# A change to a kernel

A Trainium2 kernel in raw Bass. Each change is traced through the code before it is run; then its result is given, and at the end why.

## The inputs

From the reference program:

~~~python
D_MODEL = 1024
BATCH = 1
SEQ = 256
DEPTH = 2
HEAD_DIM = 64
ROPE_THETA = 10000.0
NORM_EPS = 1e-6
NEG_INF = -1e30
D_FF = 4 * D_MODEL
Q_BLOCK = 128
MAX_POS_OFFSET = 4096
MLA_HEADS = 8
MLA_Q_RANK = 384
MLA_KV_RANK = 256
MLA_NOPE = 64
MLA_ROPE = 32
MLA_V = 64
DIL_CONFIGS = ((128, 1), (512, 4), (2048, 16))
DIL_GROUPS = len(DIL_CONFIGS)
DIL_HEADS = 4
DIFF_HEADS = 4
DIFF_DIM = 64
MOBA_HEADS = 8
MOBA_BLOCK = 256
MOBA_TOPK = 3
MOBA_Q_CHUNK = 32
N_EVEN = (DEPTH + 1) // 2
N_ODD = DEPTH // 2
EVEN_IN = MLA_Q_RANK + MLA_KV_RANK + MLA_ROPE + 3 * DIL_GROUPS * DIL_HEADS * HEAD_DIM
EVEN_OUT = MLA_HEADS * MLA_V + DIL_HEADS * HEAD_DIM
ODD_IN = 3 * DIFF_HEADS * 2 * DIFF_DIM + 3 * MOBA_HEADS * HEAD_DIM
ODD_OUT = DIFF_HEADS * 2 * DIFF_DIM + MOBA_HEADS * HEAD_DIM
GRID_W = 64
CTX_LEN = 256
N_EVEN_2 = (DEPTH + 1) // 2
N_ODD_2 = DEPTH // 2
C_HYENA = D_MODEL // 2
C_NA = D_MODEL - C_HYENA
NA_HEAD_DIM = 32
NA_HEADS = C_NA // NA_HEAD_DIM
NA_WIN_R = 8
def setup_inputs(seed=0):
    out = dict(first_inputs(seed))
    for name, value in second_inputs(seed + 1).items():
        if name != "x":
            out[name + "_2"] = value
    return out
def setup_inputs(seed=0):
    import zlib
    import numpy as np
    out = dict(_drawn_inputs(seed))
    spreads = {}
    factors = {'mla_q_lat_norm': 3.303,
     'mla_q_norm': 2.969,
     'mla_k_norm': 2.714,
     'dil_q_norm': 4.504,
     'dil_k_norm': 3.349,
     'diff_k_norm': 4.126,
     'moba_q_norm': 3.867,
     'moba_k_norm': 4.651,
     'hy_short_b_2': 2.991,
     'hy_f_freq_2': 4.273,
     'na_rpb_2': 8.479,
     'final_g_2': 8.3,
     'b_router_2': 2.951}
    for name, (base, spread) in spreads.items():
        noise = np.random.default_rng([zlib.crc32(name.encode()), seed]).standard_normal(out[name].shape)
        drawn = base * np.exp(spread * noise) if base else spread * noise
        out[name] = __import__('jax').numpy.asarray(drawn.astype(out[name].dtype))
    for name, factor in factors.items():
        out[name] = (out[name] * factor).astype(out[name].dtype)
    return out
~~~

## The kernel

This version passes the check below. Parts that the changes do not touch are left out, as marked.

~~~python
from collections import Counter
from contextlib import ExitStack, nullcontext
from dataclasses import dataclass
import numpy as np
import concourse.bass as bass
from concourse import mybir
F32 = mybir.dt.float32
F32R = mybir.dt.float32r
BF16 = mybir.dt.bfloat16
I32 = mybir.dt.int32
ALU = mybir.AluOpType
ACT = mybir.ActivationFunctionType
# ... lines 13 to 37 left out
def pack_tables_2():
# ... lines 39 to 60 left out
    fk = []
    for time in (tt, (512 - tt) % 512):
# ... lines 63 to 65 left out
        fk.append(np.concatenate([re, im0, re2], 1))
    out["k_fk"] = np.concatenate(fk, 0).astype(f)
# ... lines 68 to 78 left out
TILES = {"ada": 48, "win0": 6, "uq": 2, "ukv": 2, "out0": 2, "mlp0": 16, "mlp1": 16, "win1": 6, "out2": 2, "win2": 6,
         "out4": 2, "ffn": 17, "out6": 2, "moe": 168, "fk": 1, "fu": 1, "gm": 1, "bias": 2, "cs": 1}
def cut(name, t):
    if name in ("ada", "win0", "win1", "win2"):
        n = t % 12 if name == "ada" else t
# ... lines 84 to 92 left out
    if name == "ffn":
# ... lines 94 to 97 left out
    return {"fk": (0, 4, 0, 640), "fu": (0, 2, 0, 512), "gm": (0, 4, 0, 256), "bias": (0, 2, 2048 * t, 2048),
            "cs": (0, 2, 0, 768)}[name]
def weight(v, name, t):
    if name == "ada":
# ... lines 102 to 107 left out
    if name == "ffn":
# ... lines 109 to 113 left out
    named = {"win0": "even_w_in", "win1": "odd_w_in", "win2": "w_in_2", "out0": "even_w_out", "out2": "odd_w_out",
# ... lines 115 to 117 left out
    return v[{"fk": "k_fk", "fu": "k_fu", "gm": "k_g", "bias": "na_bias", "cs": "k_cs"}[name]]
# ... lines 119 to 155 left out
class Engine:
    def __init__(self, e, own):
        self.e, self.own, self.n, self.c, self.seen = e, own, 0, Counter(), {}
    def wait_ge(self, sem, value):
        if self.seen.get(sem.name, 0) < value:
            self.seen[sem.name] = value
            self.e.wait_ge(sem, value)
# ... lines 163 to 173 left out
class Signals:
# ... lines 175 to 179 left out
    def __getitem__(self, name):
        name = SHARED.get(name, name)
# ... lines 182 to 184 left out
    def sig(self, name, *key, by=1):
        home = SHARED.get(name, name)
# ... lines 187 to 190 left out
    def at(self, name, *key):
        return self[name], self.counted[name, key] if self.counted else 1
# ... lines 193 to 197 left out
class Plan:
# ... lines 199 to 201 left out
        self.sig, self.at, self.land, self.total = self.s.sig, self.s.at, self.s.land, self.s.total
# ... lines 203 to 299 left out
    def tables(self):
        self.accs = {}
        self.ada_of = []
        self.col_at, self.row_at = {}, {}
        cols = rows = 0
        for q in range(48):
            layer, j = q // 12, q % 12
            self.accs[q] = []
            for i in range(2 if layer == 2 and j < 4 else 1):
                self.accs[q].append(len(self.ada_of))
                self.ada_of.append((q, i))
                if j // 2 in (2, 5):
                    rows += 1
                    self.row_at[layer, j] = rows
                else:
                    cols += 1
                    self.col_at[layer, j, i] = cols
        loads = [("ada", q) for q in range(4)]
        for j in range(6):
# ... lines 319 to 331 stand in the diff
        self.load_at = {what: i for i, what in enumerate(loads)}
    def among(self, name, tiles, every, adas):
        adas, out = list(adas), []
        for i, t in enumerate(tiles):
# ... lines 336 to 341 stand in the diff
        return self.ring[i][:, 0:nk * nn].rearrange("p (k n) -> p k n", k=nk)
    def loaded(self, what):
        i = self.load_at[what]
        return self.s[f"ring{i % NSLOT}"], 16 * (i // NSLOT + 1)
    def stages(self):
        sc, xn, XN, HT = self.sc, self.xn, self.XN, self.HT
        self.U = U = v3(sc[:, 0:6144], 2)
        self.KV = KV = v3(sc[:, 6144:8192], 2)
        self.Q = v3(sc[:, 8192:9728], 2)
        self.QT = QT = v3(sc[:, 9728:11776], 8)
        self.KT = KT = v3(sc[:, 11776:13824], 8)
        self.QT2 = QT2 = v3(sc[:, 13824:15360], 6)
        self.KT2 = KT2 = v3(sc[:, 15360:16896], 6)
        self.TMP0 = [sc[:, 16896 + 384 * i:17280 + 384 * i] for i in range(4)]
        self.SQT0 = [sc[:, 18432 + 768 * i:19200 + 768 * i] for i in range(2)]
        self.KF = U[:, :, 672:1440]
        self.SQM = [U[:, i, 0:384] for i in range(2)]
        self.dil = dil = Heads("dil", [U[:, i, 1440:2208] for i in range(2)], [xn[:, 0:1536], sc[:, 18432:19968]],
                               [(0, 1), (2, 3)], [(4, 5)], 1)
        every = self.MASKB.rearrange("p (g s n) -> p g s n", g=3, s=2)[:, :, 1, :]
        for h in range(4):
            pt = v3(dil.PT[h % 2], 6)
            for b in range(2):
# ... lines 365 to 370 left out
                for g in range(3):
                    i = 4 * g + h
                    r0 = 64 * (i % 2)
                    scores.append((QT2[r0:r0 + 64, i // 2, 128 * b:128 * b + 128], KT2[r0:r0 + 64, i // 2, 0:w], w * g, w,
# ... lines 375 to 402 left out
        for h in range(4):
            pt = v3(odd.PT[h % 2], 2)
            for b in range(2):
                w = 128 * (b + 1)
                for m in range(2):
# ... lines 408 to 411 left out
                    odd.job(h, scores, w, [128 * k for k in range(b + 1)] if m else [],
                            pt[:, 0:b + 1, 128 * b:128 * b + 128], kind="second" if m else "first")
            odd.heads.append(Head(h, [U[:, kb, 1024 + 128 * h:1152 + 128 * h] for kb in range(2)], pt, 6 + h % 2,
# ... lines 415 to 510 left out
class Heads:
# ... lines 512 to 515 left out
    def job(self, h, scores, cols, blocks, view, kind="plain"):
        self.jobs.append(Job(h, scores, cols, blocks, view, kind, len(self.turned)))
        if blocks:
            self.turned.append(len(self.jobs) - 1)
            self.of[h] = self.of.get(h, []) + [len(self.jobs) - 1]
# ... lines 521 to 527 left out
    def rows(self, h, per, dv, v, pt, banks, dst, both):
        self.heads.append(Head(len(self.heads), v, pt, banks[(h // per) % len(banks)], self.groups, h % per == 0,
# ... lines 530 to 538 left out
def pool_seed(p, upto):
    while p.pool.c["tile"] < upto:
        q = p.pool.c["tile"]
        p.pool.c["tile"] += 1
        layer, j = q // 12, q % 12
        bias = p.a["ada_b" if layer < 2 else "b_ada_2"][layer % 2:layer % 2 + 1, 512 * j:512 * j + 512]
        for n in p.accs[q]:
            if n >= 4:
                p.pool.wait_ge(*p.at("summed", n - 4))
            p.pool.link(p.pool.e.memset(p.ACC[n % 4], 0.0))
            p.pool.e.dma_start(p.ACC[n % 4][0:1, :], bias).then_inc(*p.land(f"bias{n % 4}"))
def dve_products(p, count, upto):
    e = p.dve.e
    while count and p.dve.c["tile"] < upto:
        q, at = p.dve.c["tile"], p.dve.c["product"]
        accs = p.accs[q]
        k, i = at // len(accs), at % len(accs)
        n = accs[i]
        if at == 0:
            p.dve.wait_ge(*p.loaded(("ada", q)))
            p.dve.wait_ge(*p.at("silu"))
        if k == 0:
            p.dve.wait_ge(p.s[f"bias{n % 4}"], 16 * (n // 4 + 1))
        col = (p.C1 if q < 24 else p.C2) if i == 0 else p.CC
        t = p.tile(("ada", q), 8, 512)
        ins = e.scalar_tensor_tensor(out=p.ACC[n % 4], in0=t[:, k, :], scalar=col[:, k:k + 1], in1=p.ACC[n % 4],
                                     op0=ALU.mult, op1=ALU.add)
        if k == 7:
            ins.then_inc(*p.sig("acc", n))
        elif len(accs) == 1:
            p.dve.link(ins)
        elif i == 1:
            p.dve.link(ins)
        p.dve.c["product"] += 1
        if p.dve.c["product"] == 8 * len(accs):
            p.dve.c["tile"] += 1
            p.dve.c["product"] = 0
        count -= 1
def moved(p, n):
    q, i = p.ada_of[n]
    return ("gate", n) if q % 12 // 2 in (2, 5) else ("col", n)
def pe_sums(p, upto):
    e = p.pe.e
    while p.pe.c["tile"] < upto:
        q = p.pe.c["tile"]
        p.pe.c["tile"] += 1
        for i, n in enumerate(p.accs[q]):
            p.pe.wait_ge(*p.at("acc", n))
            p.pe.wait_ge(*p.at("ones"))
            if n and i == 0:
                p.pe.wait_ge(*p.at(*moved(p, n - 1)))
            b = p.ACC[n % 4]
            if moved(p, n)[0] == "gate":
                e.matmul(p.bank[7], p.ONES, b, start=True, stop=True).then_inc(*p.sig("summed", n))
                continue
            for c in range(4):
                ins = e.matmul(p.bank[7][:, 504 + 4 * i + c:505 + 4 * i + c], b[:, 128 * c:128 * c + 128], p.ONES[:, 0:1],
                               start=True, stop=True)
            ins.then_inc(*p.sig("summed", n))
def dve_columns(p, upto):
    e = p.dve.e
    while p.dve.c["moved"] < upto:
        q = p.dve.c["moved"]
        p.dve.c["moved"] += 1
        layer, j = q // 12, q % 12
        which, half = j // 2, j % 2
        for i, n in enumerate(p.accs[q]):
            if moved(p, n)[0] == "gate":
                continue
            k = {0: 0, 1: 1, 3: 2, 4: 3}[which]
            dst = p.CTXC[k] if i else p.MODC[layer][k]
            out = dst[:, 4 * half:4 * half + 4]
            sums = p.bank[7][:, 504 + 4 * i:508 + 4 * i]
            p.dve.wait_ge(*p.at("summed", p.accs[q][-1]))
            if k % 2:
                w = p.NW[2 * layer + k // 2]
                p.dve.wait_ge(*p.at("vecs"))
                e.scalar_tensor_tensor(out=out, in0=sums, scalar=1.0, in1=w[:, 4 * half:4 * half + 4],
                                       op0=ALU.add, op1=ALU.mult).then_inc(*p.sig("col", n))
            else:
                e.tensor_copy(out, sums).then_inc(*p.sig("col", n))
def act_gates(p, upto):
    while p.act.c["moved"] < upto:
        q = p.act.c["moved"]
        p.act.c["moved"] += 1
        layer, j = q // 12, q % 12
        n = p.accs[q][0]
        if moved(p, n)[0] != "gate":
            continue
        s = 2 * layer + (j // 2 == 5)
        p.act.wait_ge(*p.at("summed", n))
        if s >= 4:
            p.act.wait_ge(*p.at("gated", s - 4, 3))
        p.act.e.copy(p.GROW[s % 4][:, 512 * (j % 2):512 * (j % 2) + 512], p.bank[7]).then_inc(*p.sig("gate", n))
def mod_at(p, layer, which, i=0):
    return moved(p, p.accs[12 * layer + 2 * which + 1][i])
# ... lines 635 to 788 left out
def out_at(p, s, i):
    streams = {1: ("mlp0", 63), 3: ("mlp1", 63), 5: ("ffn", 65)}
# ... lines 791 to 932 left out
def act_exp(p, A, i):
# ... lines 934 to 937 left out
    if k >= 0:
        if A.jobs[k].kind == "first":
# ... lines 940 to 1000 left out
def act_begin(p):
# ... lines 1002 to 1032 left out
    act_gates(p, 4)
def pool_begin(p):
    p.pool.e.memset(p.ROWS, 0.0).then_inc(*p.sig("rows"))
    p.pool.e.memset(p.ONES, 1.0).then_inc(*p.sig("ones"))
    pool_seed(p, 4)
def pe_begin(p):
    p.pe.wait_ge(*p.total("cond"))
    p.pe.e.transpose(p.bank[0][:, 0:24], p.ROWS[0:24, :], p.IDENT[0:24, 0:24]).then_inc(*p.sig("condT"))
    pe_sums(p, 1)
    p.pe.wait_ge(*p.at("posf"))
    p.pe.e.transpose(p.bank[1][:, 0:128], p.ROWS, p.IDENT).then_inc(*p.sig("vecT"))
    pe_sums(p, 4)
def dve_begin(p):
# ... lines 1046 to 1048 left out
    dve_products(p, 16, 4)
    dve_columns(p, 1)
    dve_products(p, 8, 4)
# ... lines 1052 to 1055 left out
    dve_columns(p, 2)
    dve_products(p, 8, 4)
    dve_columns(p, 4)
# ... lines 1059 to 1111 left out
def pe_even(p):
    U, HT = p.U, p.HT
    pe_modulated(p, 0)
    for j in range(6):
        pe_project(p, "u0", "win0", j, U0[j], 8, lambda k, b: HT[:, k, 128 * b:128 * b + 128], lambda k: ht_at(p, 0, k))
        if j:
            pe_sums(p, 4 + j)
    pe_sums(p, 10)
# ... lines 1120 to 1142 left out
    p.pe.wait_ge(*p.at(*moved(p, p.accs[9][0])))
# ... lines 1144 to 1161 left out
    for t in range(2):
        pe_out(p, 0, 6, lambda k, b: HT[:, k, 128 * b:128 * b + 128], ready, t)
        pe_sums(p, 11 + t)
    pe_sums(p, 13)
# ... lines 1166 to 1190 left out
def dve_even(p):
# ... lines 1192 to 1194 left out
    for j in range(6):
# ... lines 1196 to 1200 left out
        dve_products(p, 8, 5 + j)
        if j:
            dve_columns(p, 4 + j)
    dve_columns(p, 10)
# ... lines 1205 to 1218 left out
    for i, one, two, end in steps(p.dil):
        dve_round(p, p.dil, one, two, end)
        if i:
            dve_products(p, 1, 13)
# ... lines 1223 to 1235 left out
    for _, one, two, end in steps(p.mla):
        dve_round(p, p.mla, one, two, end)
        dve_products(p, 1, 13)
    dve_gated(p, 0)
    dve_columns(p, 13)
# ... lines 1241 to 1247 left out
def act_even(p):
# ... lines 1249 to 1252 left out
    for j in range(6):
# ... lines 1254 to 1267 left out
        if j:
            act_gates(p, 4 + j)
    act_gates(p, 10)
# ... lines 1271 to 1309 left out
    act_gates(p, 12)
def pool_even(p):
    e, U = p.pool.e, p.U
    pool_seed(p, 13)
# ... lines 1314 to 1317 left out
                   p.RQ[:, 24 + col + h0:30 + col + h0], name, 1, 64, p.TMP0[2], p.TMP0[3])
    for i, one, two, end in steps(p.dil):
        if one is not None:
            pool_scale(p, p.dil, one)
        for m in range(3 * i, 3 * i + 3):
            if m == 1:
                p.pool.wait_ge(*p.at("putA", "ukv", 3))
                p.pool.wait_ge(*p.at("tp", "dk", 2))
                e.tensor_copy(v3(p.KF[:, 1, :], 8)[:, :, 0:64], v3(p.KV[:, 1, :], 8)[:, :, 0:64])
                e.tensor_copy(v3(p.KF[:, 1, :], 8)[:, :, 64:96], bc(U[:, 1, 640:672], 1, [128, 8, 32])).then_inc(
                    *p.sig("keysG"))
            elif 11 <= m < 19 and (m - 11) % 2 == 1:
                p.pool.wait_ge(*p.at("rstd", "m"))
                mla_rotate(p, p.pool, "G", (m - 11) // 2, 1)
    for _, one, two, end in steps(p.mla):
        if one is not None:
            pool_scale(p, p.mla, one)
    pool_seed(p, 14)
    pool_added(p, 0)
# ... lines 1337 to 1342 stand in the diff
    pe_modulated(p, s)
    for n in range(64):
        if n < 32:
            hi, lo = st.parts(p, n)
            hi, lo = p.r(hi), p.r(lo)
            out = p.bank[4 + n % 3][:, 0:256]
            p.pe.wait_ge(*p.at("lowp", st.tag, n))
            if n >= 3:
                p.pe.wait_ge(*p.at("relu", st.tag, n - 3))
            for k in range(8):
                p.pe.wait_ge(*ht_at(p, s, k))
                ins = three(p, out, (hi[:, k, :], lo[:, k, :]), (p.r(HT[:, k, :]), p.r(HTL[:, k, :])), k == 0, k == 7)
            ins.then_inc(*p.sig("piece", st.tag, n))
        else:
# ... lines 1357 to 1364 stand in the diff
    act_squares(p, s)
    act_norm(p, s)
    act_high(p, st, 0)
    act_modulated(p, s)
    p.act.wait_ge(*p.at("tp", f"n{s}", 3))
    act_high(p, st, 1)
    act_high(p, st, 2)
    for n in range(64):
        act_high(p, st, n + 3)
        if n < 32:
            q, out = p.TBM[n % 4], p.bank[4 + n % 3][:, 0:256]
            p.act.wait_ge(*p.at("piece", st.tag, n))
            if n >= 4:
                p.act.wait_ge(*p.at("hidden", st.tag, n - 4))
# ... lines 1379 to 1386 stand in the diff
    dve_low(p, st, 0)
    dve_modulated(p, s)
    dve_low(p, st, 1)
# ... lines 1390 to 1399 stand in the diff
    s, tag = 1 + 2 * l, f"mlp{l}"
    for n in range(64):
        if n < 32:
            q = p.TBM[n % 4]
            p.pool.wait_ge(*p.at("square", tag, n))
# ... lines 1405 to 1416 stand in the diff
    p.pe.e.matmul(p.bank[7][0:64, 128:384], p.FW[0:33, 0:64], p.FW[0:33, 128:384], start=True, stop=True).then_inc(
        *p.sig("filter", 0))
    pe_modulated(p, 2)
    def turn_heads(i, banks):
        for ev in rotated(p, f"h{i}"):
            p.pe.wait_ge(*ev)
        base = p.BASES[i][0]
        pe_turn(p, f"h{i}", lambda b, c: U[:, b, base + 128 * c:base + 128 * c + 128], 4, banks)
    for j in range(6):
        pe_project(p, "u1", "win1", j, 512, 8, lambda k, b: HT[:, k, 128 * b:128 * b + 128], lambda k: ht_at(p, 2, k))
        if j == 2:
            turn_heads(0, [0, 1])
        if j == 3:
            p.pe.wait_ge(*turn_at(p, "h0", 0))
            p.pe.wait_ge(*turn_at(p, "h0", 1))
            turn_heads(1, [0, 1])
        if j == 0:
            p.pe.wait_ge(*p.at("sine", "f0"))
            p.pe.e.matmul(p.bank[7][0:64, 128:384], p.FW[:, 64:128], p.H1, start=True, stop=True).then_inc(
                *p.sig("filter", 1))
        if j == 5:
# ... lines 1438 to 1445 stand in the diff
    p.pe.wait_ge(*turn_at(p, "h2", 1))
    for i, one, two, end in steps(p.odd):
        if i == 8:
            p.pe.wait_ge(*turn_at(p, "h3", 1))
        if i == 33:
# ... lines 1451 to 1457 stand in the diff
            p.pe.wait_ge(*p.at("onorm"))
            pe_turn(p, "ot", lambda b, c: p.XN[:, b, 128 * c:128 * c + 128], 4, [7])
    ready = lambda k: turn_at(p, "ot", k // 2) if k < 4 else o_at(p, p.odd, k)
# ... lines 1461 to 1467 stand in the diff
    base, name = p.BASES[i]
    c0, c1 = odd_stats(i)
    for b in range(2):
        p.dve.wait_ge(*p.at("hsq", i, b))
        p.dve.e.tensor_reduce(p.SQ[:, c0 + 8 * b:c0 + 8 * b + 8], v3(p.SQT2[b], 8), X_AXIS, ALU.add).then_inc(
            *p.sig("hss", i, b))
    p.dve.wait_ge(*p.at("hss", i, 1))
    dve_rstd(p, f"h{i}", p.SQ[:, c0:c1], p.RQ[:, c0:c1], 64)
    rotate(p, p.dve, "D", f"h{i}", v3(p.U[:, 0, base:base + 512], 8), p.RQ[:, c0:c0 + 8], name, 0, 64,
           p.TMP2[0], p.TMP2[1])
def act_heads(p, i):
    base = p.BASES[i][0]
    u = base // 256
    p.act.wait_ge(*projected(p, "u1", u))
    p.act.wait_ge(*projected(p, "u1", u + 1))
    for b in range(2):
        if i:
            p.act.wait_ge(*p.at("hss", i - 1, b))
        p.act.e.activation(v3(p.SQT2[b], 8), v3(p.U[:, b, base:base + 512], 8), ACT.Square).then_inc(*p.sig("hsq", i, b))
# ... lines 1487 to 1495 left out
    p.dve.wait_ge(*p.at("filter", i))
    p.dve.e.tensor_scalar(p.TA, p.bank[7][0:64, 128:384], p.FB[i][0:64, 0:1], p.FFREQ[0:64, i:i + 1],
                          ALU.add, ALU.mult).then_inc(*p.sig("filtered", i))
    p.dve.wait_ge(*p.at("filtered", i))
    dve_sine(p, f"f{i}", p.TA, p.TN, p.H1, 0)
def dve_odd(p):
    e, U = p.dve.e, p.U
    dve_norm(p, 2)
    dve_modulated(p, 2)
    p.dve.wait_ge(*p.at("shortT"))
    e.tensor_copy(p.VC2, p.bank[7][:, 0:64]).then_inc(*p.sig("shorts"))
    dve_filter(p, 0)
    dve_rope_table(p, "diff_q_norm", 0.125)
    dve_rope_table(p, "diff_k_norm")
    dve_rope_table(p, "moba_q_norm", 0.125)
    dve_rope_table(p, "moba_k_norm")
    for j in range(6):
        dve_put(p, "u1", 2 * j, U[:, 0, 512 * j:512 * j + 512], 512)
# ... lines 1514 to 1520 stand in the diff
            dve_turn(p, "h0", p.AT[0], 4, [0, 1])
            dve_heads(p, 1)
        if j == 3:
            dve_turn(p, "h1", p.AT[1], 4, [0, 1])
        if j == 4:
            dve_heads(p, 2)
# ... lines 1527 to 1534 stand in the diff
    e.tensor_reduce(LAM[:, 0:1], LV[:, 0:64], X_AXIS, ALU.add)
    p.dve.link(e.tensor_tensor(LV[:, 128:192], LV[:, 128:192], LV[:, 192:256], ALU.mult))
    e.tensor_reduce(LAM[:, 1:2], LV[:, 128:192], X_AXIS, ALU.add).then_inc(*p.sig("lamsum"))
    p.dve.wait_ge(*p.at("lamexp"))
    p.dve.link(e.tensor_tensor(LAM[:, 2:3], LAM[:, 1:2], LAM[:, 0:1], ALU.subtract))
    p.dve.link(e.tensor_scalar(LAM[:, 2:3], LAM[:, 2:3], -LAM_INIT, None, ALU.add))
    for i in range(4):
        ins = e.tensor_scalar(p.SUBF[:, i:i + 1], p.SUBLN, 1.0 - LAM_INIT, None, ALU.mult)
# ... lines 1543 to 1549 stand in the diff
            for b in range(2):
                p.dve.wait_ge(*p.at("osq", b))
                e.tensor_reduce(p.SQ[:, 64 + 4 * b:68 + 4 * b], v3(p.SQT2[b], 4), X_AXIS, ALU.add).then_inc(
                    *p.sig("oss", b))
            p.dve.wait_ge(*p.at("oss", 1))
# ... lines 1555 to 1563 stand in the diff
    e.dma_start(p.LV, a["diff_lambda"][0].rearrange("a b -> (a b)").partition_broadcast(128)).then_inc(*p.land("lambda"))
    e.dma_start(p.FW[0:33, 0:64], a["hy_f_w1_2"][0]).then_inc(*p.land("filters_in"))
    e.dma_start(p.FW[:, 64:128], a["hy_f_w2_2"][0]).then_inc(*p.land("filters_in"))
    e.dma_start(p.FW[0:33, 128:384], a["k_feats"]).then_inc(*p.land("filters_in"))
    p.act.wait_ge(*p.at("rows2"))
    e.dma_start(p.ROWS2[0:36, :], a["hy_short_w_2"][0].rearrange("s (k p) -> (s k) p", p=128)).then_inc(
        *p.land("shorts_in"))
    e.dma_start(p.ROWS2[36:48, :], fold(a["hy_short_b_2"][0])).then_inc(*p.land("shorts_in"))
    act_norm(p, 2)
    act_modulated(p, 2)
    act_sine(p, "f0", p.H1, p.H1)
    for j in range(6):
        act_put(p, "u1", 2 * j + 1, U[:, 1, 512 * j:512 * j + 512], 512)
        if j == 0:
            act_sine(p, "f1", p.H1, p.H1)
        if j == 1:
            act_heads(p, 0)
        if j == 2:
            act_turn(p, "h0", p.AT[0], 4, [0, 1])
            act_heads(p, 1)
        if j == 3:
            act_turn(p, "h1", p.AT[1], 4, [0, 1])
        if j == 4:
            act_heads(p, 2)
        if j == 5:
            act_turn(p, "h2", p.AT[2], 4, [0, 1])
# ... lines 1590 to 1596 stand in the diff
            act_turn(p, "h3", p.AT[3], 4, [7])
        if i == 19:
            for g in (2, 3):
                p.act.wait_ge(*o_at(p, p.odd, g))
            for b in range(2):
                e.activation(v3(p.SQT2[b], 4), v3(p.XN[:, b, 0:512], 4), ACT.Square).then_inc(*p.sig("osq", b))
            act_root(p, "o", p.SQ[:, 64:72])
        if i == 27:
            p.act.wait_ge(*p.at("subln"))
            act_turn(p, "ot", p.HT, 4, [7], p.SUBF)
def pool_odd(p):
    e = p.pool.e
    p.pool.wait_ge(*out_at(p, 1, 3))
    e.memset(p.ROWS2, 0.0).then_inc(*p.sig("rows2"))
# ... lines 1611 to 1617 stand in the diff
        if i == 19:
            p.pool.wait_ge(*p.at("rstd", "o"))
            for b in range(2):
# ... lines 1621 to 1629 stand in the diff
    p.pe.wait_ge(*p.total("w3_in"))
    p.pe.wait_ge(*p.at("gated", 3, 3))
    for u in range(8):
        b, o, s_ = u // 4, u // 2 % 2, u % 2
        if u >= 5:
            p.pe.wait_ge(*p.at("windowed", u - 5))
        e.matmul(p.bank[2 + u % 5], p.H1[:, 128 * b:128 * b + 128], p.W3[:, 512 * (2 * o + s_):512 * (2 * o + s_) + 512],
                 start=True, stop=True).then_inc(*p.sig("taps", u))
    for o in range(2):
        p.pe.wait_ge(*p.at("windowed", 7))
        for b in range(2):
            p.pe.wait_ge(*p.at("absolute", o, b))
            for s_ in range(2):
                ins = e.matmul(p.bank[5 + o], p.ONES, p.AB[:, 1024 * b + 512 * s_:1024 * b + 512 * s_ + 512],
                               start=(b == 0 and s_ == 0), stop=(b == 1 and s_ == 1))
        ins.then_inc(*p.sig("abssum", o))
    p.pe.wait_ge(*p.loaded(("fk", 0)))
    fk = p.tile(("fk", 0), 4, 640)
    for u in range(10):
# ... lines 1649 to 1653 left out
        for b in range(2):
            for s_ in range(2):
                ins = e.matmul(p.bank[2 + u % 5], fk[:, 2 * s_ + b, 128 * m:128 * m + 128], p.HR[:, b, o, s_, :],
# ... lines 1657 to 1711 left out
def pe_in2(p):
    e, HT = p.pe.e, p.HT
    for j in range(6):
        t = p.tile(("win2", j), 8, 512)
        p.pe.wait_ge(*p.loaded(("win2", j)))
        for u in range(IN2_U[j], IN2_U[j + 1]):
            ps = p.bank[2 + u % 5]
            if u >= 5:
                p.pe.wait_ge(*in2_at(p, u - 5))
            i = u - IN2_U[j]
            for c in range(2 if j < 3 else 1):
                for k in range(8):
                    if j < 3:
                        p.pe.wait_ge(*ht_at(p, 4, k))
                        ins = e.matmul(ps[:, 256 * c:256 * c + 256], t[:, k, 256 * i + 128 * c:256 * i + 128 * c + 128],
                                       HT[:, k, :], start=(k == 0), stop=(k == 7))
                    else:
                        if i >= 2:
                            p.pe.wait_ge(*turn_at(p, "ctx", k // 2))
                        src = HT if i < 2 else p.HTC
                        ins = e.matmul(ps, src[:, k, 128 * (i % 2):128 * (i % 2) + 128], t[:, k, :],
# ... lines 1733 to 1739 stand in the diff
        if "DA"[u % 2] == side:
            dst, double = banks[u]
            ps = v3(p.bank[2 + u % 5], 2) if double else p.bank[2 + u % 5]
            E.wait_ge(*p.at("in2", u))
            ins = E.e.tensor_copy(dst, ps) if side == "D" else E.e.copy(dst, ps)
            ins.then_inc(*p.sig("in2" + side, u))
def hz_at(p, u):
    return p.at("hzA" if u % 2 else "hzD", u)
def put_hz(p, E, side):
    for u in range(6):
        if "DA"[u % 2] == side:
            b, c4 = u // 3, u % 3
            dst = p.HZ[:, b, 512 * c4:512 * c4 + 512]
            E.wait_ge(*p.at("hzT", u))
            ins = E.e.tensor_copy(dst, p.bank[2 + u % 5]) if side == "D" else E.e.copy(dst, p.bank[2 + u % 5])
            ins.then_inc(*p.sig("hz" + side, u))
def pe_mix(p):
    e, UQ, KVC = p.pe.e, p.UQ, p.KVC
    pe_spectrum(p)
    pe_modulated(p, 4)
    p.pe.wait_ge(*p.at("ctxn"))
    p.pe.wait_ge(*turn_at(p, "n4", 2))
    p.pe.wait_ge(*turn_at(p, "n4", 3))
# ... lines 1763 to 1768 stand in the diff
        ps = p.bank[2 + u % 5]
        if u < 5:
            p.pe.wait_ge(*in2_at(p, 15 - (15 - u) % 5))
        else:
            p.pe.wait_ge(*hz_at(p, u - 5))
        for i in range(4):
            ins = e.transpose(ps[:, 128 * i:128 * i + 128], p.ZC[:, 4 * c4 + i, 128 * b:128 * b + 128], p.IDENT)
        ins.then_inc(*p.sig("hzT", u))
    p.pe.wait_ge(*turn_at(p, "ctx", 2))
    p.pe.wait_ge(*turn_at(p, "ctx", 3))
    pe_turn(p, "ka", lambda b, c: UQ[:, b, 512 + 128 * c:640 + 128 * c], 4, [0, 1])
    p.pe.wait_ge(*turn_at(p, "ka", 0))
    p.pe.wait_ge(*turn_at(p, "ka", 1))
    pe_turn(p, "kc", lambda b, c: KVC[:, b, 128 * c:128 * c + 128], 4, [0, 1])
    p.pe.wait_ge(*turn_at(p, "kc", 0))
    p.pe.wait_ge(*turn_at(p, "kc", 1))
    p.pe.wait_ge(*p.at("qscaled"))
    pe_turn(p, "qa", lambda b, c: UQ[:, b, 128 * c:128 * c + 128], 4, [0, 1])
    p.pe.wait_ge(*turn_at(p, "qa", 0))
# ... lines 1788 to 1794 stand in the diff
            pe_conv(p, i // 4)
    p.pe.wait_ge(*p.at("convolved", 1, 1))
    pe_turn(p, "hy", lambda b, c: p.HZ[:, b, 512 + 128 * c:640 + 128 * c], 4, [0, 1])
# ... lines 1798 to 1804 stand in the diff
    if step < 2:
        c = step
        fu = p.tile(("fu", 0), 2, 512)
        p.pe.wait_ge(*p.loaded(("fu", 0)))
        if o:
            p.pe.wait_ge(*p.at("convolved", 0, 1))
        if step:
            p.pe.wait_ge(*p.at("spectra", o, 0))
        for f, bank in ((c, 6), (2 + c, 7)):
            for b in range(2):
                ins = e.matmul(p.bank[bank], fu[:, b, 128 * f:128 * f + 128], p.HZ[:, b, 0:512],
                               start=(b == 0), stop=(b == 1))
        ins.then_inc(*p.sig("freq", o, c))
    else:
        b = step - 2
        gm = p.tile(("gm", 0), 4, 256)
        p.pe.wait_ge(*p.loaded(("gm", 0)))
        p.pe.wait_ge(*p.at("product", o, 1))
        for f in range(4):
# ... lines 1824 to 1858 left out
        c = step
        p.pool.wait_ge(*p.at("real", o, c))
        e.tensor_tensor(p.YF[c], p.YF[c], p.TM[:, 0, :], ALU.subtract)
        p.pool.wait_ge(*p.at("spectra", o, c))
        e.tensor_tensor(p.YF[2 + c], p.YF[2 + c], p.TM[:, 1, :], ALU.add).then_inc(*p.sig("product", o, c))
def act_mix(p):
    a, e = p.a, p.act.e
    p.act.wait_ge(*out_at(p, 3, 3))
    e.dma_start(p.CX, a["ctx_2"][0].rearrange("(b p) d -> p b d", p=128)).then_inc(*p.land("ctx_in"))
    e.dma_start(p.W3, a["hy_f_w3_2"][0]).then_inc(*p.land("w3_in"))
    act_squares(p, 4)
    e.dma_start(p.WIN, a["k_win"].rearrange("(b p) c -> p b c", p=128)).then_inc(*p.land("win_in"))
    act_norm(p, 4)
    act_spectrum(p)
    act_modulated(p, 4)
    p.act.wait_ge(*p.at("spectrum", 9))
    p.act.wait_ge(*p.at(*mod_at(p, 2, 0, 1)))
    p.act.wait_ge(*p.at(*mod_at(p, 2, 1, 1)))
    act_turn(p, "ctx", p.HTC, 8, [0, 1], p.CTXC[1], p.CTXC[0])
# ... lines 1878 to 1884 stand in the diff
            p.act.wait_ge(*p.at("shorts"))
# ... lines 1886 to 1891 stand in the diff
    act_turn(p, "qa", p.QA, 4, [0, 1])
    p.act.wait_ge(*p.at("tp", "kc", 1))
    for o in range(2):
        e.dma_start(p.SKIP[o], a["hy_skip_2"][0, o].partition_broadcast(128)).then_inc(*p.land("skip_in"))
# ... lines 1896 to 1902 stand in the diff
    dve_spectrum(p)
    dve_modulated(p, 4)
    dve_turn(p, "ctx", p.HTC, 8, [0, 1], p.CTXC[1], p.CTXC[0])
    e.memset(p.ZT[:, :, 0:1], 0.0)
# ... lines 1907 to 1915 stand in the diff
            for c in range(12):
                p.dve.wait_ge(*p.at("left", c))
                p.dve.link(e.scalar_tensor_tensor(out=p.ZC[:, c, :], in0=p.ZT[:, c, 1:257], scalar=p.SW[1][:, c:c + 1],
                                                  in1=p.ZC[:, c, :], op0=ALU.mult, op1=ALU.add))
                e.scalar_tensor_tensor(out=p.ZC[:, c, :], in0=p.ZT[:, c, 2:258], scalar=p.SW[2][:, c:c + 1],
                                       in1=p.ZC[:, c, :], op0=ALU.mult, op1=ALU.add).then_inc(*p.sig("short", c))
    put_hz(p, p.dve, "D")
    p.dve.wait_ge(*in2_at(p, 7))
    for b in range(2):
        ins = e.tensor_scalar(p.UQ[:, b, 0:512], p.UQ[:, b, 0:512], 32 ** -0.5, None, ALU.mult)
    ins.then_inc(*p.sig("qscaled"))
    dve_turn(p, "ka", p.KA, 4, [0, 1])
    dve_turn(p, "kc", p.KC, 4, [0, 1])
    dve_turn(p, "qa", p.QA, 4, [0, 1])
    for i, one, two, end in steps(p.na):
        dve_round(p, p.na, one, two, end)
        if i % 4 == 3 and i < 32:
# ... lines 1933 to 1948 stand in the diff
                  p.HBF, lambda t: (8, 512) if t < 11 else (min(4, 22 - 4 * (t - 11)), 1024))
def ffn_part(n):
    return n % 4 // 2, 2 * (n // 4) + n % 2
# ... lines 1952 to 1958 stand in the diff
    pe_modulated(p, 5)
    for n in range(66):
        if n < 44:
            hi, lo = st.parts(p, n)
            hi, lo = p.r(hi), p.r(lo)
            p.pe.wait_ge(*p.at("lowp", "ffn", n))
            if n >= 5:
                p.pe.wait_ge(*ffn_free(p, n - 5))
            for k in range(8):
                p.pe.wait_ge(*ht_at(p, 5, k))
                ins = three(p, p.bank[2 + n % 5][:, 0:256], (hi[:, k, :], lo[:, k, :]),
                            (p.r(HT[:, k, :]), p.r(HTL[:, k, :])), k == 0, k == 7)
            ins.then_inc(*p.sig("piece", "ffn", n))
        else:
            k = n - 44
            if k == 0:
                for q in range(39, 44):
                    p.pe.wait_ge(*ffn_free(p, q))
            p.pe.wait_ge(*p.at("hidden", "ffn", k))
            pe_down(p, st, n, 5, lambda k, b: tuple(p.r(p.HF[i][:, k, 128 * b:128 * b + 128]) for i in range(2)), k, 22)
        pe_sums(p, FFN_SUMS.get(n, 0))
def act_ffn(p):
# ... lines 1981 to 1988 left out
    for n in range(66):
        act_high(p, st, n + 5)
        if n < 44:
            m, j = ffn_part(n)
            if m == 0:
                p.act.wait_ge(*p.at("piece", "ffn", n))
# ... lines 1995 to 1997 left out
        act_gates(p, FFN_SUMS.get(n - 2, 0))
def dve_ffn(p):
# ... lines 2000 to 2005 left out
    for n in range(66):
        dve_low(p, st, n + 5)
        if n < 44:
            m, j = ffn_part(n)
            if m:
                p.dve.wait_ge(*p.at("silued", j))
                p.dve.wait_ge(*p.at("piece", "ffn", n))
                if j >= 4:
                    p.dve.wait_ge(*p.at("hidden", "ffn", j - 4))
                p.dve.e.tensor_tensor(p.FBF[j % 4], p.TBF[j % 4], p.bank[2 + n % 5][:, 0:256], ALU.mult).then_inc(
                    *p.sig("prod", j))
        if n >= 2:
            dve_products(p, 1 if n < 44 else 2, 48)
        dve_columns(p, FFN_SUMS.get(n - 2, 0))
    dve_gated(p, 5)
def pool_ffn(p):
    e = p.pool.e
    for j in range(22):
        f, hi, lo = p.FBF[j % 4], p.HF[0][:, j, :], p.HF[1][:, j, :]
# ... lines 2025 to 2032 stand in the diff
def pe_fourier(p):
    e = p.pe.e
    cs = p.tile(("cs", 0), 2, 768)
    pe_modulated(p, 6)
    p.pe.wait_ge(*p.loaded(("cs", 0)))
    for u in range(12):
        ps = p.bank[2 + u % 5]
        if u >= 5:
            p.pe.wait_ge(*fourier_at(p, u - 5))
        if u < 8:
            g, b = u // 2, u % 2
            for k in range(2):
                p.pe.wait_ge(*ht_at(p, 6, 2 * g + k))
                ins = e.matmul(ps, p.HT[:, 2 * g + k, 128 * b:128 * b + 128], cs[:, k, 0:512], start=(k == 0), stop=(k == 1))
        else:
            g = u - 8
            for b in range(2):
                p.pe.wait_ge(*fourier_at(p, 2 * g + b))
# ... lines 2051 to 2072 left out
    cut = []
# ... lines 2074 to 2350 left out
def sp_loads(p, whats):
    for what in whats:
        i = p.load_at[what]
        if i >= NSLOT:
            p.sp.wait_ge(*freed(p, p.loads[i - NSLOT]))
# ... lines 2356 to 2360 left out
def freed(p, what):
    name, t = what
    at = p.at
    if name == "ada":
        return at("acc", p.accs[t][-1])
    if name in ("win0", "win1", "uq", "ukv"):
        return at("proj", {"win0": "u0", "win1": "u1"}.get(name, name), 2 * t + 1)
    if name == "win2":
# ... lines 2369 to 2373 left out
    if name == "ffn":
# ... lines 2375 to 2379 left out
    return {"fk": at("fkdone", 9), "fu": at("freq", 1, 1), "gm": at("time", 1, 1), "cs": at("four", 11)}[name]
def sp_program(p):
# ... lines 2382 to 2385 left out
    sp_loads(p, [what for what in p.loads if what[0] != "moeb"])
# ... lines 2387 to 2454 left out
def more_sp(p):
    sp_loads(p, [what for what in p.loads if what[0] == "moeb"])
# ... lines 2457 to 2546 left out
~~~

## The check

Each version is built for the chip and then run in the instruction-level simulator with its race detector on. The run must end, and the outputs must be finite and agree with the reference within bounds. A version can fail by a data race, a semaphore race, a deadlock, NaN or inf, wrong values, a read of memory that it has not written, or a refusal by the build. The simulator fills memory that was never written with NaN and refuses most reads of bytes that still belong to an earlier tile. The race detector takes semaphore waits and drains, with what follows from them, as order. Queue order serves between TensorE's matmuls and transposes, except in the row-tile case below; on another engine it does not order a compute instruction's write after an earlier compute instruction's read, whatever the distance. It also counts as data races, when nothing orders them, two engines on one PSUM bank and 32-partition quadrant, reads included; two matmuls from different row tiles of one tiling mode into one bank and quadrant; and two Pool instructions in which different Q7 cores both read or both write the same 16 partitions, the cores being counted from each operand's start partition. A wait on an engine's compute instruction covers its earlier compute instructions. Most reads of SBUF or PSUM bytes last written under another tensor's name are refused, padding included.

## Change 1, to the kernel above

~~~diff
--- before.py
+++ after.py
@@ -319,13 +319,12 @@
             loads += [("win0", j), ("ada", 4 + j)]
         loads += [("uq", 0), ("uq", 1), ("ukv", 0), ("ukv", 1), ("ada", 10), ("ada", 11), ("out0", 0), ("ada", 12),
                   ("out0", 1)]
-        loads += self.among("mlp0", range(16), 2, range(13, 20))
-        loads += self.among("win1", range(6), 1, range(20, 24)) + [("ada", 24), ("out2", 0), ("ada", 25), ("out2", 1)]
-        loads += self.among("mlp1", range(16), 2, range(26, 33))
-        loads += [("fk", 0)] + self.among("win2", range(6), 1, range(33, 39))
+        loads += self.among_mlp("mlp0", 13)
+        loads += self.among("win1", range(6), 1, range(22, 25)) + [("ada", 25), ("out2", 0), ("ada", 26), ("out2", 1)]
+        loads += self.among_mlp("mlp1", 27)
+        loads += [("fk", 0)] + self.among("win2", range(6), 1, range(36, 42))
         loads += [("fu", 0), ("gm", 0), ("bias", 0), ("bias", 1), ("out4", 0), ("out4", 1)]
-        loads += self.among("ffn", range(10), 2, range(39, 44)) + [("ffn", 10)]
-        loads += self.among("ffn", range(11, 17), 1, range(44, 48))
+        loads += self.among("ffn", range(17), 2, range(42, 48))
         loads += [("cs", 0), ("out6", 0), ("out6", 1)]
         loads += [(tag, t) for tag in ("moe", "moeb") for t in range(8 * 21)]
         self.loads = loads
@@ -336,6 +335,14 @@
             out.append((name, t))
             if i % every == every - 1 and adas:
                 out.append(("ada", adas.pop(0)))
+        return out
+    def among_mlp(self, name, first):
+        out = self.among(name, range(8), 2, range(first, first + 4))
+        for t in range(8, 16):
+            out.append((name, t))
+            if t in (9, 10, 11, 13, 14):
+                first += 1
+                out.append(("ada", first + 3))
         return out
     def tile(self, what, nk, nn):
         i = self.load_at[what] % NSLOT
@@ -1337,6 +1344,8 @@
 def mlp_stream(p, l):
     return Stream(f"mlp{l}", pieces(range(8), False, lambda t: 8, 512, 1024) + pieces(range(8, 16), True, lambda t: 4, 1024, 1024),
                   p.HBM, lambda t: (8, 512) if t < 8 else (4, 1024))
+MLP_ADA = (13, 27)
+MLP_SUMS = {13: 1, 21: 2, 29: 3, 37: 4, 42: 5, 47: 6, 53: 7, 58: 8, 62: 9}
 def pe_mlp(p, l):
     s, st = 1 + 2 * l, mlp_stream(p, l)
     HT, HTL = p.HT, p.HTLM
@@ -1357,8 +1366,7 @@
             k = n - 32
             p.pe.wait_ge(*p.at("hidden", st.tag, k))
             pe_down(p, st, n, s, lambda k, b: tuple(p.r(p.HID[i][:, k, 128 * b:128 * b + 128]) for i in range(2)), k, 32)
-        if n % 8 == 5 and n >= 13:
-            pe_sums(p, 13 * l + 13 + n // 8)
+        pe_sums(p, MLP_ADA[l] + MLP_SUMS.get(n, 0))
 def act_mlp(p, l):
     e = p.act.e
     s, st = 1 + 2 * l, mlp_stream(p, l)
@@ -1379,8 +1387,8 @@
             e.activation(q, out, ACT.Relu).then_inc(*p.sig("relu", st.tag, n))
             p.act.wait_ge(*p.at("relu", st.tag, n))
             e.activation(p.r(p.HID[0][:, n, :]), q, ACT.Square).then_inc(*p.sig("square", st.tag, n))
-        if n % 8 == 7 and n >= 15:
-            act_gates(p, 13 * l + 13 + n // 8)
+        act_gates(p, MLP_ADA[l] + MLP_SUMS.get(n - 2, 0))
+    act_gates(p, MLP_ADA[l] + 9)
 def dve_mlp(p, l):
     s, st = 1 + 2 * l, mlp_stream(p, l)
     dve_norm(p, s)
@@ -1390,10 +1398,10 @@
     dve_low(p, st, 2)
     for n in range(64):
         dve_low(p, st, n + 3)
-        if 2 <= n < 58:
-            dve_products(p, 2 if l and n < 18 else 1, 20 + 13 * l)
-        if n % 8 == 7 and n >= 15:
-            dve_columns(p, 13 * l + 13 + n // 8)
+        if n >= 2:
+            dve_products(p, 2 if (l and n < 10) or (n >= 32 and n % 2) else 1, MLP_ADA[l] + 9)
+        dve_columns(p, MLP_ADA[l] + MLP_SUMS.get(n - 2, 0))
+    dve_columns(p, MLP_ADA[l] + 9)
     dve_gated(p, s)
 def pool_mlp(p, l):
     e = p.pool.e
@@ -1405,12 +1413,13 @@
             p.pool.link(e.tensor_tensor(q, q, q, ALU.mult))
             e.tensor_tensor(p.r(p.HID[1][:, n, :]), q, p.r(p.HID[0][:, n, :]), ALU.subtract).then_inc(
                 *p.sig("hidden", tag, n))
-        if n % 8 == 4 + 2 * l and n < 62:
-            pool_seed(p, 13 * l + 15 + n // 8)
+        if n % 8 == 4 + 2 * l and n < 32:
+            pool_seed(p, MLP_ADA[l] + 2 + n // 8)
+    pool_seed(p, MLP_ADA[l] + 9)
     pool_added(p, s)
 def pe_odd(p):
     U, HT = p.U, p.HT
-    p.pe.wait_ge(*p.at(*moved(p, p.accs[19][0])))
+    p.pe.wait_ge(*p.at(*moved(p, p.accs[21][0])))
     p.pe.wait_ge(*p.total("shorts_in"))
     p.pe.e.transpose(p.bank[7][:, 0:128], p.ROWS2, p.IDENT).then_inc(*p.sig("shortT"))
     p.pe.wait_ge(*p.total("filters_in"))
@@ -1438,8 +1447,7 @@
             p.pe.wait_ge(*turn_at(p, "h1", 0))
             p.pe.wait_ge(*turn_at(p, "h1", 1))
             turn_heads(2, [0, 1])
-        if j >= 2:
-            pe_sums(p, 19 + j)
+        pe_sums(p, (0, 0, 23, 24, 0, 25)[j])
     p.pe.wait_ge(*projected(p, "u1", 10))
     p.pe.wait_ge(*projected(p, "u1", 11))
     p.pe.wait_ge(*turn_at(p, "h2", 0))
@@ -1451,7 +1459,7 @@
             p.pe.wait_ge(*turn_at(p, "ot", 1))
         pe_round(p, p.odd, one, two, end)
         if i == 3:
-            p.pe.wait_ge(*p.at(*moved(p, p.accs[23][0])))
+            p.pe.wait_ge(*p.at(*moved(p, p.accs[24][1])))
             turn_heads(3, [7])
         if i == 27:
             p.pe.wait_ge(*o_at(p, p.odd, 5))
@@ -1461,7 +1469,7 @@
     for t in range(2):
         pe_out(p, 2, 8, lambda k, b: HT[:, k, 128 * b:128 * b + 128], ready, t)
         p.pe.wait_ge(*o_at(p, p.odd, 7))
-        pe_sums(p, 25 + t)
+        pe_sums(p, 26 + t)
 def odd_stats(i):
     return 16 * i, 16 * i + 16
 def dve_heads(p, i):
@@ -1514,7 +1522,7 @@
         if j == 0:
             dve_filter(p, 1)
         else:
-            dve_products(p, 8, min(20 + j, 24))
+            dve_products(p, 8, 25)
         if j == 1:
             dve_heads(p, 0)
         if j == 2:
@@ -1527,8 +1535,7 @@
         if j == 5:
             dve_turn(p, "h2", p.AT[2], 4, [0, 1])
             dve_heads(p, 3)
-        if j >= 2:
-            dve_columns(p, 19 + j)
+        dve_columns(p, (0, 0, 23, 24, 0, 25)[j])
     LV, LAM = p.LV, p.LAM
     p.dve.wait_ge(*p.total("lambda"))
     p.dve.link(e.tensor_tensor(LV[:, 0:64], LV[:, 0:64], LV[:, 64:128], ALU.mult))
@@ -1543,7 +1550,7 @@
     ins.then_inc(*p.sig("subln"))
     for i, one, two, end in steps(p.odd):
         dve_round(p, p.odd, one, two, end)
-        dve_products(p, 1, 26)
+        dve_products(p, 1, 27)
         if i == 3:
             dve_turn(p, "h3", p.AT[3], 4, [7])
         if i == 19:
@@ -1555,9 +1562,9 @@
             dve_rstd(p, "o", p.SQ[:, 64:72], p.RQ[:, 64:72], 128)
         if i == 27:
             dve_turn(p, "ot", p.HT, 4, [7], p.SUBF)
-    dve_columns(p, 25)
+    dve_columns(p, 26)
     dve_gated(p, 2)
-    dve_columns(p, 26)
+    dve_columns(p, 27)
 def act_odd(p):
     a, e, U = p.a, p.act.e, p.U
     act_squares(p, 2)
@@ -1590,7 +1597,7 @@
             act_heads(p, 3)
     p.act.wait_ge(*p.at("lamsum"))
     e.activation(p.LAM[:, 0:2], p.LAM[:, 0:2], ACT.Exp).then_inc(*p.sig("lamexp"))
-    act_gates(p, 24)
+    act_gates(p, 25)
     for i, one, two, end in steps(p.odd):
         act_round(p, p.odd, one, two, end)
         if i == 3:
@@ -1611,7 +1618,7 @@
     for j in range(6):
         if j in (1, 2, 4, 5):
             pool_heads(p, (0, 0, 1, 0, 2, 3)[j])
-        pool_seed(p, (22, 23, 24, 24, 25, 26)[j])
+        pool_seed(p, (25, 25, 25, 25, 26, 27)[j])
     for i, one, two, end in steps(p.odd):
         if one is not None:
             pool_scale(p, p.odd, one)
@@ -1621,9 +1628,8 @@
                 o = v3(p.XN[:, b, 0:512], 4)
                 ins = e.tensor_tensor(o, o, bc(p.RQ[:, 64 + 4 * b:68 + 4 * b], 2, [128, 4, 128]), ALU.mult)
             ins.then_inc(*p.sig("onorm"))
-    pool_seed(p, 27)
+    pool_seed(p, 28)
     pool_added(p, 2)
-    pool_seed(p, 28)
 def pe_spectrum(p):
     e = p.pe.e
     p.pe.wait_ge(*p.at("sine", "f1"))
@@ -1733,7 +1739,7 @@
                                        start=(k == 0), stop=(k == 7))
             ins.then_inc(*p.sig("in2", u))
         if j:
-            pe_sums(p, 33 + j)
+            pe_sums(p, 36 + j)
 def put_in2(p, E, side, j):
     banks = in2_banks(p)
     for u in range(IN2_U[j], IN2_U[j + 1]):
@@ -1763,6 +1769,7 @@
     pe_turn(p, "ctx", lambda b, c: p.CX[:, b, 128 * c:128 * c + 128], 8, [0, 1])
     p.pe.wait_ge(*p.at("spectrum", 9))
     pe_in2(p)
+    pe_sums(p, 42)
     p.pe.wait_ge(*p.at("short", 11))
     for u in range(6):
         b, c4 = u // 3, u % 3
@@ -1788,7 +1795,7 @@
     p.pe.wait_ge(*turn_at(p, "qa", 1))
     for u in range(1, 6):
         p.pe.wait_ge(*hz_at(p, u))
-    p.pe.wait_ge(*p.at(*moved(p, p.accs[37][0])))
+    p.pe.wait_ge(*p.at(*moved(p, p.accs[41][0])))
     for i, one, two, end in steps(p.na):
         pe_round(p, p.na, one, two, end)
         if i % 4 == 3 and i < 32:
@@ -1798,7 +1805,6 @@
     ready = lambda k: turn_at(p, "hy", k // 2) if k < 4 else o_at(p, p.na, k - 4)
     for t in range(2):
         pe_out(p, 4, 8, lambda k, b: p.HT[:, k, 128 * b:128 * b + 128], ready, t)
-    pe_sums(p, 39)
 def pe_conv(p, m):
     e = p.pe.e
     o, step = m // 4, m % 4
@@ -1878,7 +1884,7 @@
     for j in range(6):
         put_in2(p, p.act, "A", j)
         if j:
-            act_gates(p, 33 + j)
+            act_gates(p, 36 + j)
         if j == 3:
             p.act.wait_ge(*in2_at(p, 4))
             p.act.wait_ge(*in2_at(p, 5))
@@ -1886,6 +1892,7 @@
             for c in range(12):
                 e.activation(p.ZC[:, c, :], p.ZT[:, c, 0:256], ACT.Identity, bias=p.SB[:, c:c + 1],
                              scale=p.SW[0][:, c:c + 1]).then_inc(*p.sig("left", c))
+    act_gates(p, 42)
     put_hz(p, p.act, "A")
     act_turn(p, "ka", p.KA, 4, [0, 1])
     act_turn(p, "kc", p.KC, 4, [0, 1])
@@ -1896,7 +1903,6 @@
     for i, one, two, end in steps(p.na):
         act_round(p, p.na, one, two, end)
     act_turn(p, "hy", p.HT, 4, [0, 1])
-    act_gates(p, 39)
 def dve_mix(p):
     e = p.dve.e
     dve_norm(p, 4)
@@ -1907,9 +1913,9 @@
     e.memset(p.ZT[:, :, 257:258], 0.0).then_inc(*p.sig("edges"))
     for j in range(6):
         put_in2(p, p.dve, "D", j)
-        dve_products(p, 8, 34 + j)
+        dve_products(p, 8, 37 + j)
         if j:
-            dve_columns(p, 33 + j)
+            dve_columns(p, 36 + j)
         if j == 3:
             p.dve.wait_ge(*in2_at(p, 5))
             p.dve.wait_ge(*in2_at(p, 4))
@@ -1933,16 +1939,15 @@
             dve_conv(p, i // 4)
     dve_turn(p, "hy", p.HT, 4, [0, 1])
     dve_gated(p, 4)
-    dve_columns(p, 39)
 def pool_mix(p):
-    pool_seed(p, 39)
+    pool_seed(p, 42)
     for i, one, two, end in steps(p.na):
         if one is not None:
             pool_scale(p, p.na, one)
         if i % 4 == 3 and i < 32:
             pool_conv(p, i // 4)
-    pool_seed(p, 40)
     pool_added(p, 4)
+    pool_seed(p, 46)
 def ffn_stream(p):
     return Stream("ffn", pieces(range(11), False, lambda t: 8, 512, 1024)
                   + pieces(range(11, 17), True, lambda t: min(4, 22 - 4 * (t - 11)), 1024, 1024),
@@ -1952,7 +1957,7 @@
 def ffn_free(p, n):
     m, j = ffn_part(n)
     return p.at("prod", j) if m else p.at("silued", j)
-FFN_SUMS = {13: 40, 21: 41, 29: 42, 37: 43, 46: 44, 50: 45, 54: 46, 58: 47, 62: 48}
+FFN_SUMS = {13: 43, 21: 44, 29: 45, 37: 46, 46: 47, 52: 48}
 def pe_ffn(p):
     st = ffn_stream(p)
     HT, HTL = p.HT, p.HTLF
@@ -2025,8 +2030,7 @@
         p.pool.wait_ge(*p.at("prod", j))
         p.pool.link(e.tensor_copy(p.r(hi), f))
         e.tensor_tensor(p.r(lo), f, p.r(hi), ALU.subtract).then_inc(*p.sig("hidden", "ffn", j))
-        pool_seed(p, {2: 41, 6: 42, 10: 43, 14: 44, 18: 45, 20: 46, 21: 47}.get(j, 0))
-    pool_seed(p, 48)
+        pool_seed(p, {8: 47, 12: 48}.get(j, 0))
     pool_added(p, 5)
 def fourier_at(p, u):
     return p.at("fourA" if u % 2 else "fourD", u)
~~~

### Trace

1. Hunks, in diff order.
- `tables`: load order. New `among_mlp` places `ada` 13-21 within mlp0 and 27-35 within mlp1; win1 carries 22-24, then 25, 26; win2 36-41; ffn 42-47.
- `MLP_ADA`, `MLP_SUMS`: new schedule for PE sums, ACT gates and DVE columns in the MLPs, through bank 7 and `ACC[n % 4]`.
- `dve_mlp`, `pool_mlp`: product counts and seeds up to `MLP_ADA[l] + 9`.
- `pe_odd`: waits on acc of 21; sums `(0, 0, 23, 24, 0, 25)[j]`; the wait before `turn_heads(3, [7])` moves to `accs[24][1]`; out2 sums 26 and 27.
- `dve_odd`, `act_odd`, `pool_odd`: limits 25, 26, 27; `act_gates(p, 25)` after the ACT loop; seeds 25-28.
- mix: sums, columns and gates up to 42; seeds 42 and 46.
- ffn: `FFN_SUMS` from 43; seeds 47, 48.

2. Tile and accumulator numbers. Only layer 2 with j < 4 has two accumulators, so `accs[q] = [q]` for q < 24, and `accs[24] = [24, 25]` up to `accs[27] = [30, 31]`. `moved` gives "gate" when `q % 12 // 2` is 2 or 5. Tiles 16, 17, 22, 23, 28, 29, 34, 35, 40, 41, 46, 47 are gates; the rest are columns.

3. Load list. `among_mlp("mlp0", 13)`: the first eight weight tiles carry 13-16. Then t = 9, 10, 11, 13, 14 raise `first` to 14..18 and append 17..21. Every tile 13-21 appears once; for mlp1, 27-35 likewise. win1 gets 22, 23, 24; win2 gets 36-41; ffn gets 42-47 after t = 1, 3, ..., 11. No tile is missing or doubled. `NSLOT` is left out, so ring reuse distances cannot be formed.

4. MLP 0 products. Do the accumulators finish before PE asks? DVE starts at n = 2 with one product per trip, giving n - 1 through n = 31. Tile 13 ends at n = 9 (PE asks at 13), 14 at 17 (21), 15 at 25 (29). From 32, odd trips give two: tile 16 ends at 33 (37), 17 at 38 (42), 18 at 43 (47), 19 at 49 (53), 20 at 54 (58), 21 at 59 (62). PE at n already needs `lowp` n, which DVE issues at n - 3, so the margin of three or four trips asks for no later DVE trip. In MLP 1, tile 27 needs 16 products, and trips 2..9 give two each, ending at 9 again. These counts close.

5. MLP gates. PE sums gate tile 16 at n = 37. ACT evacuates it with `act_gates(p, MLP_ADA[l] + MLP_SUMS.get(n - 2, 0))` at trip 39. PE sums 17 at 42 after waiting for gate 16; ACT moves 17 at trip 44, and PE sums 18 at 47. ACT's trip 44 reads ahead to `act_high` 47; its slot wait is left out. The final entry at 62 has its counterpart after the loops in `act_gates(p, MLP_ADA[l] + 9)` and the same for `dve_columns`. After MLP 0 the PE counter is 22, and ACT has handled tiles through 21.

6. MLP seeds. At n = 4, 12, 20, 28 the Pool seeds up to 15, 16, 17, 18. Seed 17 waits `summed` 13, given at PE n = 13. After the Pool loop, seeds 18-21 wait `summed` 14-17, given at PE 21, 29, 37, 42. Pool has no further `hidden` to give by then, so nothing in PE's MLP 0 stream waits on it, except through later accumulators that follow these seeds. Closed.

7. `pe_odd` start. `accs[21][0]` is a column, moved by `dve_columns(p, 22)` at the end of `dve_mlp`, so the bank 7 transpose follows that read. At j = 2, `pe_sums(p, 23)` runs tile 22, a gate, whose matmul overwrites all of `p.bank[7]`, including the 128:384 filter result. Is the filter still unread? PE waits `acc` 22, which DVE completes at j = 1 in `dve_products(p, 8, 25)`, after `dve_filter(p, 1)` at j = 0 and the `VC2` copy before it. A wait on an engine's compute instruction covers its earlier compute instructions, so this overwrite is ordered. The Trainium skill's PSUM page says collisions must be semaphore-guarded by bank and quadrant; that wait does so.

8. `pe_odd` at j = 3. `pe_sums(p, 24)` runs q = 23, n = 23. The lines are `if n and i == 0:` and `p.pe.wait_ge(*p.at(*moved(p, n - 1)))`. `moved(p, 22)` is `("gate", 22)`. Who signals it, and when? Only `act_gates` increments it: `e.copy(p.GROW[s % 4]...).then_inc(*p.sig("gate", n))`. ACT left MLP 0 with its `moved` counter at 22, so tile 22 is still to do.

9. ACT's path to that signal. In `act_odd`, the whole loop is printed: `act_put` each trip, `act_sine` at 0, `act_heads` and `act_turn` at 1 to 5. No `act_gates` is in it. After it come `p.act.wait_ge(*p.at("lamsum"))`, the Exp, and only then `act_gates(p, 25)`. To get there, ACT must pass j = 4, where `act_heads(p, 2)` has `p.act.wait_ge(*projected(p, "u1", u))`, with head group 2's columns, and at j = 5 `act_turn(p, "h2", ...)`, which reads transposes that PE issues in its j == 5 branch.

10. Can PE issue these first? PE's program is one in-order stream: project j = 3, `turn_heads(1, [0, 1])`, then `pe_sums(p, 24)`, and only then project j = 4 and j = 5. The wait on gate 22 stands in front of both. ACT cannot complete j = 5's turn before PE issues `turn_heads(2, [0, 1])`; PE cannot issue it before gate 22; gate 22 follows ACT's j = 5. The cycle is closed. It is reinforced by `lamsum`, which DVE gives only after its own six puts.

11. Was this so earlier? Formerly j = 3 summed tile 21, whose predecessor 20 is a column that DVE moves inside its loop. Tile 22 was summed at j = 4 (predecessor 21, a column), and tile 23 at j = 5, after project 5 and `turn_heads(2, ...)`. ACT could finish its loop and reach the gates. Moving tile 23 from j = 5 to j = 3 is what puts the wait ahead of the work that ACT needs.

12. Remaining places, briefly. `pe_sums` at j = 5 runs tile 24 with two column sums, and the h3 turn waits for `accs[24][1]`; DVE would move it at its j = 5. The mix sums reach 42 after `pe_in2`, with ACT and DVE given matching 42 limits. ffn ends at 48 on trip 52. None precedes the cycle of step 10.

13. Weighing. The MLP counts hold and the bank 7 overwrite is ordered, but PE waits at j = 3 for gate 22, while ACT's copy stands behind PE's j = 5 work. It does not depend on timing, so a deadlock in the odd layer is the forecast. Load-ring distances remain unprinted; a fault there would be a hang too.

Verdict before the run: it deadlocks (chance of passing: 3 in 100).

### Result

The version deadlocked.

~~~text
DeadlockException: Deadlock detected!
simulate(): machine quiescent with 22 timeline(s) still parked — deadlock:
  core 0 I-12572: parked on SemWait { wait: SyncWait { sync_type: semaphore, id: 116, ant_name: Some("s_proj"), wait_mode: sem_ge_imm, wait_value: Some(30), wait_reg: None }, receive_overhead_ns: 8 }
  core 0 I-15889: parked on SemWait { wait: SyncWait { sync_type: semaphore, id: 116, ant_name: Some("s_proj"), wait_mode: sem_ge_imm, wait_value: Some(29), wait_reg: None }, receive_overhead_ns: 7 }
  core 0 I-170: parked on SemWait { wait: SyncWait { sync_type: semaphore, id: 115, ant_name: Some("s_acc"), wait_mode: sem_ge_imm, wait_value: Some(26), wait_reg: None }, receive_overhead_ns: 0 }
[cut]
~~~

## Trying a fix

Steps 8 to 10 found it. The printed s_proj waits for 30 and 29 are likely the j = 4 evacuations, and s_acc 26 SP awaiting acc 25; the list is cut. ACT must copy gates 22 and 23 inside its loop: gate 23 otherwise closes a second cycle through lamsum.

~~~diff
--- before.py
+++ after.py
@@ -1591,4 +1591,5 @@
         if j == 3:
             act_turn(p, "h1", p.AT[1], 4, [0, 1])
+            act_gates(p, 24)
         if j == 4:
             act_heads(p, 2)
~~~

At j = 3 ACT waits only for sums 22 and 23. PE issues turn_heads(1) before either gate wait can bind, so both copies finish. Then tile 24 sums at j = 5, DVE moves it and reaches lamsum. GROW[3] is free, and the gate order is unchanged. The later counts close from the printed lines, but ring distances and the mix and ffn order, which the deadlock hid, remain a risk. Chance of passing: 83 in 100.

The patched version passed the check.

The run confirms that the added `act_gates(p, 24)` cures the cycle; the patched version was not run on a chip. The change's schedule stays, but ACT's stream now holds its j = 4 work behind sums 22 and 23. The kept `act_gates(p, 25)` copies nothing. "inside its loop" is too strict for gate 23: before the `lamsum` wait would do. "ACT waits only for sums 22 and 23" omits that trip's put and turn. The `s_proj` and SP readings guess at left-out lines.

## Why change 1 failed

The deciding rule is from the code: each stream runs its waits in program order, so a signal must not stand behind a wait that needs, directly or through another engine, work that its waiter issues later. Before the change, PE awaited gate 22 at j = 5, after all six projections and `turn_heads(2, [0, 1])`. No column sum in the loop stood behind gate 23, so DVE could reach `lamsum`. A chip would hang too, since the Trainium skill's page on debugging hangs names unsatisfiable dependencies or semaphore waits as a cause.

The trace in hindsight. Steps 8 to 10 decided it. Two side remarks are false, and neither bears on the deadlock. Step 2's "the rest are columns" overlooks that tiles 4, 5, 10 and 11 are gates too. Step 1 has the mix columns reach 42, but `dve_columns(p, 36 + j)` ends at 41, which suffices because tile 41 is a gate. The product ends 33, 38, 43, 49, 54 and 59 in step 4, the seeds in step 6 and the earlier order in step 11 recount correctly.

Step 12 passes over the wait on gate 23 in front of tile 24's sums at j = 5. DVE's `dve_columns` needs those sums before `lamsum`, and ACT's late gate call stood behind `lamsum`, so curing gate 22 alone would have left a second cycle.

Steps 3 and 13 left the ring distances open because `NSLOT` is left out. The patched version keeps the same load order, so the simulator met no hang there.

To carry over. When sums are rescheduled between engines, check for each moved sum that the evacuation of its predecessor (here a gate row copied by ACT) stands in the other engine's stream before any wait that needs, directly or through a third engine, work that the waiting engine issues later.
